# A change to a kernel

A Trainium2 kernel in raw Bass. Each change is traced through the code before it is run; then its result is given, and at the end why.

## The inputs

From the reference program:

~~~python
D_MODEL = 1024
BATCH = 1
SEQ = 512
DEPTH = 1
CHUNK = 64
SSD_DIM = D_MODEL
SSD_HEAD_DIM = 64
SSD_HEADS = SSD_DIM // SSD_HEAD_DIM
SSD_NGROUPS = 2
SSD_STATE = 128
SSD_CONV = 4
POOL_DIM = D_MODEL
POOL_WINDOWS = (2, 4, 8, 16)
POOL_GROUPS = len(POOL_WINDOWS)
POOL_GROUP_DIM = POOL_DIM // POOL_GROUPS
MIX_DIM = SSD_DIM + POOL_DIM
CONV_DIM = SSD_DIM + 2 * SSD_NGROUPS * SSD_STATE
IN_DIM = SSD_DIM + CONV_DIM + SSD_HEADS + POOL_DIM
D_FF = 2816
NORM_EPS = 1e-6
kernel_name = "hybrid_ssd_pool_macaron_block"
_drawn_inputs = setup_inputs
def setup_inputs(seed: int = 0) -> dict:
    key = jax.random.key(seed)
    ks = jax.random.split(key, 24)
    f32 = jnp.float32
    def nrm(k, shape, scale):
        return jax.random.normal(k, shape, f32) * scale
    def gain(k, shape):
        return 1.0 + 0.05 * jax.random.normal(k, shape, f32)
    L = DEPTH
    dt0 = jnp.exp(jax.random.uniform(ks[9], (L, SSD_HEADS), f32) * (math.log(0.1) - math.log(1e-3)) + math.log(1e-3))
    dt_bias = dt0 + jnp.log(-jnp.expm1(-dt0))
    return {
        "x": jax.random.normal(ks[0], (BATCH, SEQ, D_MODEL), f32),
        "ffn1_norm": gain(ks[1], (L, D_MODEL)),
        "ffn1_w_gate": nrm(ks[2], (L, D_MODEL, D_FF), D_MODEL ** -0.5),
        "ffn1_w_up": nrm(ks[3], (L, D_MODEL, D_FF), D_MODEL ** -0.5),
        "ffn1_w_down": nrm(ks[4], (L, D_FF, D_MODEL), D_FF ** -0.5),
        "mix_norm": gain(ks[5], (L, D_MODEL)),
        "w_in": nrm(ks[6], (L, D_MODEL, IN_DIM), D_MODEL ** -0.5),
        "conv_w": nrm(ks[7], (L, SSD_CONV, CONV_DIM), SSD_CONV ** -0.5),
        "conv_b": nrm(ks[8], (L, CONV_DIM), 0.02),
        "dt_bias": dt_bias,
        "a_log": jnp.log(jax.random.uniform(ks[10], (L, SSD_HEADS), f32, 1.0, 16.0)),
        "d_skip": gain(ks[11], (L, SSD_HEADS)),
        "ssd_norm": gain(ks[12], (L, SSD_DIM)),
        "pool_w": nrm(ks[13], (L, POOL_GROUPS, POOL_GROUP_DIM, POOL_GROUP_DIM), POOL_GROUP_DIM ** -0.5),
        "pool_scale": gain(ks[14], (L, POOL_DIM)),
        "w_out": nrm(ks[15], (L, MIX_DIM, D_MODEL), MIX_DIM ** -0.5),
        "ffn2_norm": gain(ks[16], (L, D_MODEL)),
        "ffn2_w_gate": nrm(ks[17], (L, D_MODEL, D_FF), D_MODEL ** -0.5),
        "ffn2_w_up": nrm(ks[18], (L, D_MODEL, D_FF), D_MODEL ** -0.5),
        "ffn2_w_down": nrm(ks[19], (L, D_FF, D_MODEL), D_FF ** -0.5),
        "final_norm": gain(ks[20], (D_MODEL,)),
    }
def setup_inputs(seed=0):
    import zlib
    import numpy as np
    out = dict(_drawn_inputs(seed))
    spreads = {}
    factors = {'conv_b': 4.047, 'ffn2_norm': 3.817}
    for name, (base, spread) in spreads.items():
        noise = np.random.default_rng([zlib.crc32(name.encode()), seed]).standard_normal(out[name].shape)
        drawn = base * np.exp(spread * noise) if base else spread * noise
        out[name] = __import__('jax').numpy.asarray(drawn.astype(out[name].dtype))
    for name, factor in factors.items():
        out[name] = (out[name] * factor).astype(out[name].dtype)
    return out
~~~

## The kernel

This version passes the check below. Parts that the changes do not touch are left out, as marked.

~~~python
from contextlib import ExitStack
import numpy as np
import concourse.bass as bass
from concourse import mybir
F32 = mybir.dt.float32
F32R = mybir.dt.float32r
ALU = mybir.AluOpType
ACT = mybir.ActivationFunctionType
P = 128
S = 512
D = 1024
DK = D // P
DFF = 2816
FT = DFF // P
EPS = 1e-6
HEADS = 16
HD = D // HEADS
GROUPS = 2
HG = HEADS // GROUPS
LOW = 32
SPLIT = LOW + HEADS
STATE = 128
CH = 128
NC = S // CH
HALF = S // 2
TAPS = 4
CONV = D + 2 * GROUPS * STATE
CT = CONV // P
WINDOWS = (2, 4, 8, 16)
PG = D // len(WINDOWS)
PAD = 16
RING = 4
UB = 8
DOWN = (6, 6, 5, 5)
DOWN0 = (0, 6, 12, 17)
LAST_BANK, LAST_TOKENS, LAST_STAT = (5, 1), (7, 3), (0, 2)
N_GU = 2 * FT
N_DOWN = 4 * DK
M_FFN1 = 0
M_MIX = N_GU + N_DOWN
U_DT = 0
U_CONV = 1
U_Z = U_CONV + CT
U_U = U_Z + DK
U_POOL = U_U + DK
U_OUTP = U_POOL + 2
U_OUTS = U_OUTP + DK
M_FFN2 = M_MIX + U_OUTS + DK
N_UNITS = M_FFN2 + N_GU + N_DOWN
CONV_ORDER = (8, 9, 10, 11, 0, 1, 2, 3, 4, 5, 6, 7)
R_N1, R_MIX, R_N2, R_CW, R_CB = 0, 8, 16, 24, 24 + TAPS * CT
R_SSDN = R_CB + CT
R_PS = R_SSDN + DK
R_ALL = R_PS + DK
POOL_BANKS = (1, 0, 2, 3, 4, 5, 6, 7)
SCRATCH = ("dt", "b0", "b1", "acs", "col", "x0", "x1", "x2", "x3", "state00", "state01", "state02",
           "x4", "x5", "x6", "x7", "state10", "state11", "state12", "stat0", "stat1")
SC = {name: i for i, name in enumerate(SCRATCH)}
U_ORDER = (6, 7, 4, 5, 2, 3, 0, 1)
SPLIT_AT = (12, 14, 15)
def cols(tile):
    return slice(tile * S, (tile + 1) * S) if isinstance(tile, int) else bass.ds(tile * S, S)
def block(tile):
    return slice(tile * P, (tile + 1) * P) if isinstance(tile, int) else bass.ds(tile * P, P)
def one(i):
    return slice(i, i + 1) if isinstance(i, int) else bass.ds(i, 1)
def build(nc, t, out):
    with ExitStack() as ctx:
        def sb(name, shape, dt=F32):
            return ctx.enter_context(nc.sbuf_tensor(name, shape, dt))
        def sem(name):
            return ctx.enter_context(nc.semaphore(name))
        raw = sb("w_raw", [P, RING, UB, P])
        whi = sb("w_hi_part", [P, RING, UB, P], F32R)
        wlo = sb("w_lo_part", [P, RING, UB, P], F32R)
        xT = sb("xT", [P, DK * S])
        xghi = sb("xghi", [P, DK * S], F32R)
# ... lines 78 to 93 left out
        def at(name, offset, shape, dt=F32):
            return nc.alloc_sbuf_tensor_at(name, shape, dt, offset=base + offset)
        KB = 1024
# ... lines 97 to 145 left out
        PB = [ctx.enter_context(nc.psum_tensor(f"bank{i}", [P, S], F32)) for i in range(8)]
        landed = [sem(f"landed{i}") for i in range(RING)]
        w_hi, w_lo = sem("w_hi"), sem("w_lo")
        unit_done = sem("unit_done")
# ... lines 150 to 182 left out
        tstat, tstd, trstd = sem("tstat"), sem("tstd"), sem("trstd")
        half_landed = [sem(f"half_landed{i}") for i in range(RING)]
        first_hi, first_lo = sem("first_hi"), sem("first_lo")
        in_sq, in_inv, in_diags = sem("in_sq"), sem("in_inv"), sem("in_diags")
        out_even, out_odd = sem("out_even"), sem("out_odd")
        dve_own = sem("dve_own")
        wg = [w[0].rearrange("(k p) f -> p k f", p=P) for w in (t["ffn1_w_gate"], t["ffn2_w_gate"])]
        wu = [w[0].rearrange("(k p) f -> p k f", p=P) for w in (t["ffn1_w_up"], t["ffn2_w_up"])]
        wd = [w[0].rearrange("(k p) f -> p k f", p=P) for w in (t["ffn1_w_down"], t["ffn2_w_down"])]
        w_in = t["w_in"][0].rearrange("(k p) f -> p k f", p=P)
# ... lines 193 to 195 left out
        def slot(m):
            return m % RING
        def sums_before(p):
            return (DK + 1) * (p - 1) + 1
        def use(m, i):
            return (m // RING) * 16 + 16 + i * 16
        def half(h):
            return slice(h * HALF, (h + 1) * HALF)
        def doublings(i):
            return U_ORDER[i] // 2 + 1
        def pool_output(engine, q):
            if q % 4 == 3:
                engine.wait_ge(unit_done, M_MIX + U_POOL + q // 4 + 1)
            else:
                engine.wait_ge(pool_mm, q + 1 - (q + 1) // 4)
        blk = ctx.enter_context(nc.Block())
        @blk.sync
        def _(sp):
            def fetch(m, i, src, blocks=UB, width=P):
                sp.wait_ge(w_hi, i * RING + (m - RING + 1))
                sp.wait_ge(w_lo, i * RING + (m - RING + 1))
                dst = raw[:, slot(m), 0:blocks, :]
                if width != P:
                    dst = raw[:, slot(m), :, :].rearrange("p (g c) n -> p g (c n)", c=width // P)
                sp.dma_start(dst, src).then_inc(landed[slot(m)], 16)
            def ffn_fetch(f, m0):
                def gate_up(i):
                    for j in range(4):
                        w = (wg, wu)[j % 2][f]
                        c = i * (2 * P) + (j // 2) * P
                        c = slice(c, c + P) if isinstance(c, int) else bass.ds(c, P)
                        fetch(m0 + j, i, w[:, :, c])
                if f:
                    gate_up(0)
                with sp.Fori(1, FT // 2) as i:
                    gate_up(i)
                with sp.Fori(0, DK) as i:
                    for j in range(4):
                        fetch(m0 + N_GU + j, i, wd[f][:, DOWN0[j]:DOWN0[j] + DOWN[j], block(i)], DOWN[j])
            rows = ((t["ffn1_norm"], R_N1), (t["mix_norm"], R_MIX), (t["ffn2_norm"], R_N2),
                    (t["ssd_norm"], R_SSDN), (t["pool_scale"], R_PS), (t["conv_b"], R_CB))
            def row(a, r, landing):
                v = a[0].rearrange("(k p) -> k p", p=P)
                sp.dma_start(prow[r:r + v.shape[0], :], v).then_inc(landing, 16)
            row(*rows[0], norm_landed)
            for lo in (0, UB // 2):
                ks = slice(lo, lo + UB // 2)
                for m in range(RING):
                    w = (wg, wu)[m % 2][0]
                    landing = half_landed[m] if lo == 0 else landed[m]
                    sp.dma_start(raw[:, m, ks, :], w[:, ks, block(m // 2)]).then_inc(landing, 16)
            for a, r in rows[1:]:
                row(a, r, par_landed)
            sp.dma_start(prow[R_CW:R_CW + TAPS * CT, :],
                         t["conv_w"][0].rearrange("w (k p) -> (w k) p", p=P)).then_inc(par_landed, 16)
            ffn_fetch(0, M_FFN1)
            sp.dma_start(dt_bias[:, :], t["dt_bias"][0].rearrange("(h a) -> h a", a=1)).then_inc(alog_landed, 16)
            sp.dma_start(a_exp[:, :], t["a_log"][0].partition_broadcast(P)).then_inc(alog_landed, 16)
            sp.dma_start(skip_row[:, :], t["d_skip"][0].partition_broadcast(P)).then_inc(alog_landed, 16)
            m = M_MIX
            fetch(m + U_DT, 0, w_in[:, :, T0:T0 + P])
            for i, tile in enumerate(CONV_ORDER):
                fetch(m + U_CONV + i, 0, w_in[:, :, C0 + tile * P:C0 + (tile + 1) * P])
            for i in range(DK):
                fetch(m + U_Z + i, 0, w_in[:, :, Z0 + i * P:Z0 + (i + 1) * P])
            for i, tile in enumerate(U_ORDER):
                fetch(m + U_U + i, 0, w_in[:, :, V0 + tile * P:V0 + (tile + 1) * P])
            for i in range(2):
                fetch(m + U_POOL + i, 0, pool_w[:, 4 - 4 * i:8 - 4 * i, :], width=PG)
            for i in range(DK):
                fetch(m + U_OUTP + i, 0, w_out[:, DK:2 * DK, block(i)])
            for i in range(DK):
                fetch(m + U_OUTS + i, 0, w_out[:, 0:DK, block(i)])
            ffn_fetch(1, M_FFN2)
            for c in range(NC):
                sp.wait_ge((out_even, out_odd)[c % 2], c // 2 + 1)
                sp.dma_start(out[0, block(c), :], xtok[:, c, :]).then_inc(out_landed, 16)
            sp.wait_ge(out_landed, 16 * NC)
        @blk.gpsimd
        def _(pool):
            pool.memset(ident[:, :], 0.0).then_inc(pool_own, 1)
            pool.memset(causal[:, :], 1.0).then_inc(pool_own, 1)
            pool.memset(ones[:, :], 1.0).then_inc(consts, 1)
            pool.memset(eps[:, :], EPS).then_inc(consts, 1)
            pool.memset(sumsq[:, :], 0.0).then_inc(sum_own, 1)
            pool.wait_ge(pool_own, 2)
            pool.affine_select(out=ident[:, :], in_=ident[:, :], compare_op=ALU.not_equal, fill=1.0,
                               base=0, pattern=[[-1, P]], channel_multiplier=1).then_inc(consts, 1)
            pool.affine_select(out=causal[:, :], in_=causal[:, :], compare_op=ALU.is_ge, fill=0.0,
# ... lines 285 to 287 left out
            def sum_squares(p, adds=DK):
                pool.wait_ge(rstd_ready, p)
                pool.memset(sumsq[:, :], 0.0).then_inc(sum_own, 1)
                def add(d, e):
                    pool.wait_ge(sq_ready, d + (DK * (p - 1) + 1))
                    pool.wait_ge(sum_own, d + (sums_before(p) + 1))
                    pool.tensor_tensor(sumsq[:, :], sumsq[:, :], sq[:, e, :], ALU.add).then_inc(sum_own, 1)
                with pool.Fori(0, adds // 2) as i:
                    for e in range(2):
                        add(i * 2 + e, e)
                if adds % 2:
                    add(adds - 1, 0)
            def gates(f):
                with pool.Fori(0, FT // 2) as i:
                    for e in range(2):
                        pool.wait_ge(g_silu, i * 2 + (FT * f + e + 1))
                        pool.wait_ge(rstd_ready, 1 + 2 * f)
                        pool.tensor_tensor(gsilu[:, e, :], gsilu[:, e, :], rstd[:, :], ALU.mult).then_inc(g_r, 1)
# ... lines 306 to 318 left out
            def state_input(j):
                pool.wait_ge(scr_read, SC[f"x{j}"] + 1)
                pool.wait_ge(decay_ready, 1)
                if j >= DK // 2:
                    pool.wait_ge(scr_ready, SC["state02"] + 1)
                w = sm3("wst")[:, 0:NC - 1, 2 * j:2 * j + 2].unsqueeze(3).to_broadcast([P, NC - 1, 2, HD])
                pool.tensor_tensor(
                    xst[:, j % 4, :, :].rearrange("p c (e q) -> p c e q", e=2),
                    xdt[:, j, 0:NC - 1, :].rearrange("p c (e q) -> p c e q", e=2), w, ALU.mult).then_inc(xst_ready, 1)
# ... lines 328 to 338 left out
            for h in range(HEADS):
                if h < 4:
                    state_input(4 + h)
                if h >= DK:
# ... lines 343 to 347 left out
                    for step in range(doublings(i)):
                        add = pool.tensor_tensor(conv[:, step % 2, PAD:], src[:, PAD:],
                                                 src[:, PAD - shift:PAD + S - shift], ALU.add)
                        if step < doublings(i) - 1:
                            sums += 1
                            add.then_inc(pool_own, 1)
                            pool.wait_ge(pool_own, sums)
                        else:
                            add.then_inc(win_ready, 1)
                        src, shift = conv[:, step % 2, :], 2 * shift
# ... lines 358 to 371 left out
        def _(act):
            def convert(m, i=0):
                act.wait_ge(landed[slot(m)], use(m, i))
                if not (isinstance(i, int) and m + RING * i < RING):
                    act.wait_ge(unit_done, i * RING + (m - RING + 1))
                act.activation(whi[:, slot(m)], raw[:, slot(m)], ACT.Copy).then_inc(w_hi, 1)
            def norm_hi(p, d, gain):
                act.wait_ge(x_ready, d + (DK * p + 1))
                act.activation(xghi[:, cols(d)], xT[:, cols(d)], ACT.Copy,
                               scale=par[:, one(d + gain)]).then_inc(xg_hi, 1)
            def square(p, d, e, x):
                act.wait_ge(rstd_ready, p)
                act.wait_ge(x_ready, d + (DK * p + 1))
                act.wait_ge(sum_own, d + sums_before(p))
                act.activation(sq[:, e, :], x, ACT.Square).then_inc(sq_ready, 1)
            def rms(p):
                act.wait_ge(stat_ready, p + 1)
                act.activation(sq[:, 0, :], PB[6][:, :], ACT.Sqrt, bias=eps[:, 0:1], scale=1.0 / D).then_inc(std_ready, 1)
            def gate_up(f, m0, i, split=0):
                for j in range(4):
                    e, hidden = j // 2, i * 2 + (FT * f + j // 2)
                    if j % 2 == 0:
                        act.wait_ge(g_scaled, hidden + 1)
                        act.activation(gsilu[:, e, :], gscaled[:, e, :], ACT.Silu).then_inc(g_silu, 1)
                    else:
                        act.wait_ge(act_ready, hidden + 1)
                        act.activation(acthi[:, cols(i * 2 + e)], act32[:, e, :], ACT.Copy).then_inc(act_hi, 1)
                    if j >= split:
                        convert(m0 + j + RING, i)
            for i in range(DK // 2):
                two = slice(2 * i * P, 2 * (i + 1) * P)
                act.dma_start(xload[:, :, two],
                              t["x"][0, :, two].rearrange("(c p) f -> p c f", p=P)).then_inc(x_landed[i], 16)
            act.wait_ge(par_T, 1)
            act.activation(par[:, 0:DK], PB[7][:, 0:DK], ACT.Copy).then_inc(par_ready, 1)
            act.wait_ge(consts, 4)
            act.wait_ge(par_ready, 1)
            def first_hi_half(m, h):
                act.wait_ge((half_landed, landed)[h][m], 16)
                ks = slice(h * (UB // 2), (h + 1) * (UB // 2))
                act.activation(whi[:, m, ks], raw[:, m, ks], ACT.Copy).then_inc((first_hi, w_hi)[h], 1)
            def tile_hi(d):
                norm_hi(0, d, R_N1)
            tile_hi(0)
            first_hi_half(0, 0)
            tile_hi(1)
            for m in (1, 2):
                first_hi_half(m, 0)
            for d in (2, 3):
                tile_hi(d)
            first_hi_half(3, 0)
            for d in (4, 5):
                tile_hi(d)
            for m in (0, 1):
                first_hi_half(m, 1)
            for d in (6, 7):
                tile_hi(d)
            for m in (2, 3):
                first_hi_half(m, 1)
            for c in range(NC):
                act.activation(in_sq_out[:, c, :], xload[:, c, :], ACT.Square,
                               accum_out=in_rms[:, 0, c:c + 1]).then_inc(in_sq, 1)
            act.wait_ge(in_sq, NC)
            act.activation(in_rms[:, 0, :], in_rms[:, 0, :], ACT.Sqrt, bias=eps[:, 0:1],
                           scale=1.0 / D).then_inc(std_ready, 1)
            act.wait_ge(par_T, 2)
            act.activation(par[:, DK:], PB[7][:, DK:R_ALL], ACT.Copy).then_inc(par_ready, 1)
            for m in (RING, RING + 1):
                convert(m)
            gate_up(0, M_FFN1, 0, split=2)
            with act.Fori(1, FT // 2) as i:
                gate_up(0, M_FFN1, i)
            with act.Fori(0, DK // 2) as i:
                for e in range(2):
                    for j in range(4):
                        if j == 3:
                            square(1, i * 2 + e, e, xT[:, cols(i * 2 + e)])
                            norm_hi(1, i * 2 + e, R_MIX)
                        convert(N_GU + 4 * e + j + RING, i * 2)
            M = M_MIX
            rms(1)
            convert(M + U_DT + RING)
            def silu(i):
                tile = CONV_ORDER[i]
                dst = (xsT[:, cols(tile)] if tile < DK else
                       bT[:, tile - DK, :] if tile < DK + GROUPS else cT[:, tile - DK - GROUPS, :])
                act.wait_ge(conv_sum, i + 1)
                act.activation(dst, conv[:, i % 2, PAD:], ACT.Silu).then_inc(silu_done, 1)
            def exps(h):
                act.wait_ge(d_ready, h + 1)
                act.activation(cbuf[:, h % 2, CH:], PB[4 + h % 2][:, CH:], ACT.Exp).then_inc(ea_ready, 1)
                act.activation(ebuf[:, h % 2, :], ebuf[:, h % 2, :], ACT.Exp).then_inc(e_ready, 1)
            for i, tile in enumerate(CONV_ORDER):
                m = U_CONV + i
                convert(M + m + RING)
                if i >= 2:
                    act.wait_ge(silu_done, i - 1)
# ... lines 469 to 493 left out
            def split_hi(i):
                if i == 3:
                    pool_output(act, 1)
                elif i == 2:
                    act.wait_ge(a_bc, HEADS)
                else:
                    act.wait_ge(y_done, DK)
                for k in range(2):
                    act.wait_ge(pooled_ready, 2 * i + k + 1)
                    act.activation(splits[i][0][k][:, :], pooled[:, cols(U_ORDER[2 * i + k])], ACT.Copy).then_inc(sp_hi, 1)
# ... lines 504 to 552 left out
            def down(i, last=False):
                for e in range(1 if last else 2):
                    for j in range(4):
                        convert(M_FFN2 + N_GU + 4 * e + j + RING, i * 2)
                        if j == 3:
                            square(3, i * 2 + e, e, xnew[:, e, :])
# ... lines 559 to 562 left out
            for h in range(2):
                act.wait_ge(half_ready, h + 1)
                act.activation(sq[:, 1, half(h)], xnew[:, 1, half(h)], ACT.Square).then_inc(half_sq, 1)
                two = slice(2 * h, 2 * h + 2)
                act.wait_ge(tstat, h + 1)
                act.activation(tok_rms[:, 0, two], PB[LAST_STAT[h]][:, 0:2], ACT.Sqrt,
# ... lines 569 to 574 left out
        def _(dve):
            chain = [0]
            def link(ins):
                chain[0] += 1
                ins.then_inc(dve_own, 1)
                dve.wait_ge(dve_own, chain[0])
            def convert(m, i=0):
                dve.wait_ge(w_hi, i * RING + (m + 1))
                dve.tensor_tensor(wlo[:, slot(m)], raw[:, slot(m)], whi[:, slot(m)].bitcast(F32),
                                  ALU.subtract).then_inc(w_lo, 1)
            def norm_lo(p, d, gain):
                dve.wait_ge(xg_hi, d + (DK * p + 1))
                dve.scalar_tensor_tensor(out=xglo[:, cols(d)], in0=xT[:, cols(d)], scalar=par[:, one(d + gain)],
                                         in1=xghi[:, cols(d)].bitcast(F32), op0=ALU.mult,
                                         op1=ALU.subtract).then_inc(xg_lo, 1)
            def inverse(p):
                dve.wait_ge(std_ready, p + 1)
                dve.reciprocal(rstd[:, :], sq[:, 0, :]).then_inc(rstd_ready, 1)
                dve.wait_ge(rstd_ready, p + 1)
            def gate_up(f, m0, i, split=0):
                for j in range(4):
                    e, hidden = j // 2, i * 2 + (FT * f + j // 2)
                    dve.wait_ge(unit_done, i * RING + (m0 + j + 1))
                    if j % 2 == 0:
                        dve.tensor_tensor(gscaled[:, e, :], PB[j][:, :], rstd[:, :], ALU.mult).then_inc(g_scaled, 1)
                    else:
                        dve.wait_ge(g_r, hidden + 1)
                        dve.tensor_tensor(act32[:, e, :], PB[j][:, :], gsilu[:, e, :], ALU.mult).then_inc(act_ready, 1)
                        dve.wait_ge(act_hi, hidden + 1)
                        dve.tensor_tensor(actlo[:, cols(i * 2 + e)], act32[:, e, :],
                                          acthi[:, cols(i * 2 + e)].bitcast(F32), ALU.subtract).then_inc(act_lo, 1)
                    if j >= split:
                        convert(m0 + j + RING, i)
            def move(d):
                dve.wait_ge(x_in, d + 1)
                dve.tensor_copy(xT[:, cols(d)], PB[4 + d % 4][:, :]).then_inc(x_ready, 1)
            def first_lo_half(m, h):
                dve.wait_ge((first_hi, w_hi)[h], m + 1)
                ks = slice(h * (UB // 2), (h + 1) * (UB // 2))
                dve.tensor_tensor(wlo[:, m, ks], raw[:, m, ks], whi[:, m, ks].bitcast(F32),
                                  ALU.subtract).then_inc((first_lo, w_lo)[h], 1)
            for d in (0, 1):
                move(d)
            first_lo_half(0, 0)
            for d in (0, 1):
                norm_lo(0, d, R_N1)
            first_lo_half(1, 0)
            for d in (2, 3):
                move(d)
            for m in (2, 3):
                first_lo_half(m, 0)
            for d in (2, 3):
                norm_lo(0, d, R_N1)
            for d in (4, 5, 6, 7):
                move(d)
            for m in (0, 1):
                first_lo_half(m, 1)
            for d in (4, 5, 6, 7):
                norm_lo(0, d, R_N1)
            for m in (2, 3):
                first_lo_half(m, 1)
            dve.wait_ge(std_ready, 1)
            dve.reciprocal(in_rms[:, 1, :], in_rms[:, 0, :]).then_inc(in_inv, 1)
            dve.wait_ge(in_inv, 1)
            for c in range(NC):
                dve.tensor_scalar(in_diag[:, block(c)], ident[:, :], in_rms[:, 1, c:c + 1], None,
                                  ALU.mult).then_inc(in_diags, 1)
            dve.wait_ge(stat_ready, 1)
            dve.tensor_copy(rstd[:, :], PB[6][:, :]).then_inc(rstd_ready, 1)
            dve.wait_ge(rstd_ready, 1)
            for m in (RING, RING + 1):
                convert(m)
            gate_up(0, M_FFN1, 0, split=2)
            with dve.Fori(1, FT // 2) as i:
                gate_up(0, M_FFN1, i)
            with dve.Fori(0, DK // 2) as i:
                for e in range(2):
                    for j in range(4):
                        d = i * 2 + e
                        if j == 3:
                            dve.wait_ge(unit_done, i * 8 + (N_GU + 4 * e + 4))
                            dve.scalar_tensor_tensor(out=xT[:, cols(d)], in0=PB[4 + e][:, :], scalar=0.5,
                                                     in1=xT[:, cols(d)], op0=ALU.mult, op1=ALU.add).then_inc(x_ready, 1)
                            norm_lo(1, d, R_MIX)
                        convert(N_GU + 4 * e + j + RING, i * 2)
            M = M_MIX
            def scratch(n):
                dve.wait_ge(scr_ready, n + 1)
                return PB[2 + n % 2]
            def project(q, dst):
                dve.wait_ge(unit_done, M + q + 1)
                rows = dst.shape[0]
                dve.tensor_tensor(dst, PB[q % 2][0:rows, :], rstd[0:rows, :], ALU.mult).then_inc(proj_read, 1)
            def log1p_atanh():
                dve.wait_ge(exp_ready, 1)
                link(dve.tensor_scalar(sm("den"), sm("e"), 2.0, None, ALU.add))
                link(dve.reciprocal(sm("den"), sm("den")))
                link(dve.tensor_tensor(sm("t"), sm("e"), sm("den"), ALU.mult))
                link(dve.tensor_tensor(sm("t2"), sm("t"), sm("t"), ALU.mult))
# ... lines 674 to 689 left out
            def x_times_dt(j):
                w = sm3("dt")[:, :, 2 * j:2 * j + 2].unsqueeze(3).to_broadcast([P, NC, 2, HD])
                dve.tensor_tensor(xdt[:, j, :, :].rearrange("p c (e q) -> p c e q", e=2),
                                  scratch(SC[f"x{j}"])[:, :].rearrange("p (c e q) -> p c e q", c=NC, e=2),
                                  w, ALU.mult).then_inc(scr_read, 1)
            def state(g, c):
                n = SC[f"state{g}{c}"]
                bank = scratch(n)
                if c == 0:
                    dve.tensor_copy(prev[:, g, 0, :], bank[:, :]).then_inc(scr_read, 1)
                else:
                    if c == 1:
                        dve.wait_ge(decay_ready, 2)
# ... lines 703 to 707 left out
            def difference(h):
                dve.wait_ge(a_bc, h + 1)
                if h >= 2:
                    dve.wait_ge(y_done, h // 2 * 2)
                for c in range(NC):
                    exponent = dve.tensor_scalar(ebuf[:, h % 2, block(c)], PB[4 + h % 2][:, block(c)],
                                                 sm3("acs")[:, c, h:h + 1], 0.0, ALU.subtract, ALU.min)
                exponent.then_inc(d_ready, 1)
            def weigh(h):
                g = h // HG
                dve.wait_ge(e_ready, h + 1)
                dve.tensor_tensor(ebuf[:, h % 2, :], ebuf[:, h % 2, :], gm[:, g, :], ALU.mult).then_inc(m_ready, 1)
                dve.wait_ge(ea_ready, h + 1)
                dve.tensor_tensor(cbuf[:, h % 2, CH:], cbuf[:, h % 2, CH:], cT[:, g, CH:], ALU.mult).then_inc(ce_ready, 1)
            def skip(p):
                dve.wait_ge(y_done, 2 * p + 2)
                dve.scalar_tensor_tensor(out=xsT[:, cols(p)], in0=xsT[:, cols(p)],
                                         scalar=skip_col[:, p:p + 1], in1=PB[6 + p % 2][:, :],
                                         op0=ALU.mult, op1=ALU.add).then_inc(y_read, 1)
            def pool_mean(i):
                tile = U_ORDER[i]
                n = WINDOWS[tile // 2] - 1
                total = conv[:, (doublings(i) - 1) % 2, :]
                frame = proj[:, i % 2, :]
                dve.wait_ge(win_ready, i + 1)
                dve.scalar_tensor_tensor(out=pooled[:, tile * S + n:(tile + 1) * S], in0=total[:, PAD + n:],
                                         scalar=1.0 / (n + 1), in1=frame[:, PAD + n:], op0=ALU.mult, op1=ALU.subtract)
                head = pooled[:, tile * S:tile * S + n]
                link(dve.tensor_tensor(head, total[:, PAD:PAD + n], inv_count[:, 0:n], ALU.mult))
                dve.tensor_tensor(head, head, frame[:, PAD:PAD + n], ALU.subtract).then_inc(pooled_ready, 1)
            def split_lo(i):
                for k in range(2):
                    dve.wait_ge(sp_hi, 2 * i + k + 1)
                    dve.tensor_tensor(splits[i][1][k][:, :], pooled[:, cols(U_ORDER[2 * i + k])],
                                      splits[i][0][k][:, :].bitcast(F32), ALU.subtract).then_inc(sp_lo, 1)
# ... lines 743 to 749 left out
            for e in range(2):
                rows = slice(e * HD, (e + 1) * HD)
                link(dve.tensor_copy(skip_col[rows, :], pairs[rows, :, e]))
            dve.wait_ge(pads, 2)
            dve.wait_ge(consts, 4 + PAD)
            for i, tile in enumerate(CONV_ORDER):
# ... lines 756 to 767 left out
                for tap in range(1, TAPS - 1):
# ... lines 769 to 773 left out
                    if tap < TAPS - 2:
                        link(stt)
                    else:
                        stt.then_inc(conv_done, 1)
                if m == 2:
# ... lines 779 to 788 left out
                if m == 7:
                    dve.wait_ge(acs_hi, 1)
                    low = slice(LOW, SPLIT)
                    dve.tensor_tensor(acs_split[low, :], acsT[low, :], acs_split[low, :].bitcast(F32),
                                      ALU.subtract).then_inc(acs_lo, 1)
# ... lines 794 to 810 left out
            for h in range(HEADS):
# ... lines 812 to 816 left out
                if h < DK:
                    project(m, zT[:, cols(h)])
                else:
                    u = h - DK
                    dve.wait_ge(unit_done, M + m + 1)
# ... lines 822 to 875 left out
            with dve.Fori(0, 2) as i:
                for j in range(4):
                    d = i * 4 + j
                    dve.wait_ge(unit_done, d + (M + U_OUTS + 1))
                    dve.tensor_tensor(xT[:, cols(d)], PB[4 + j % 2][:, :], xT[:, cols(d)], ALU.add).then_inc(x_ready, 1)
                    norm_lo(2, d, R_N2)
                    convert(M + U_OUTS + j + RING, i)
            inverse(2)
# ... lines 884 to 886 left out
            def tokens(d, e):
                dve.wait_ge(tok_ready, d + 1)
                dve.tensor_tensor(xtok[:, :, block(d)], PB[6 + e][:, :].rearrange("p (c f) -> p c f", c=NC),
                                  gain_out[:, block(d)].unsqueeze(1).to_broadcast([P, NC, P]), ALU.mult).then_inc(tok_read, 1)
            def down(i, last=False):
                for e in range(1 if last else 2):
                    d = i * 2 + e
                    for j in range(4):
                        m = N_GU + 4 * e + j
                        if j == 1 and not (isinstance(i, int) and i == 0 and e == 0):
                            tokens(d - 1, 1 - e)
                        if j == 3:
                            dve.wait_ge(unit_done, i * 8 + (M_FFN2 + m + 1))
                            if not (isinstance(i, int) and i == 0):
                                dve.wait_ge(sq_ready, d + (2 * DK - 1))
                            dve.scalar_tensor_tensor(out=xnew[:, e, :], in0=PB[4 + e][:, :], scalar=0.5,
                                                     in1=xT[:, cols(d)], op0=ALU.mult, op1=ALU.add).then_inc(x_ready, 1)
                        convert(M_FFN2 + m + RING, i * 2)
# ... lines 905 to 912 left out
            for h in range(2):
                dve.wait_ge(half_done, h + 1)
                dve.scalar_tensor_tensor(out=xnew[:, 1, half(h)], in0=PB[LAST_BANK[h]][:, 0:HALF], scalar=0.5,
                                         in1=xT[:, d * S + h * HALF:d * S + (h + 1) * HALF],
                                         op0=ALU.mult, op1=ALU.add).then_inc(half_ready, 1)
                two = slice(2 * h, 2 * h + 2)
                dve.wait_ge(half_tok, h + 1)
                dve.tensor_tensor(xtok[:, two, block(d)],
                                  PB[LAST_TOKENS[h]][:, 0:HALF].rearrange("p (c f) -> p c f", c=2),
                                  gain_out[:, block(d)].unsqueeze(1).to_broadcast([P, 2, P]), ALU.mult).then_inc(tok_read, 1)
                dve.wait_ge(tstd, h + 1)
                dve.reciprocal(tok_rms[:, 1, two], tok_rms[:, 0, two]).then_inc(trstd, 1)
# ... lines 925 to 929 left out
        def _(pe):
            def products(bank, m, i, blocks, hi, lo, k0, first=True, last=True, ready=None,
                         order=None, midway=None, width=P):
                pe.wait_ge(w_hi, i * RING + (m + 1))
                pe.wait_ge(w_lo, i * RING + (m + 1))
                s = slot(m)
                for n, k in enumerate(order or range(blocks)):
                    if midway and n == blocks // 2:
                        midway()
                    if ready:
                        pe.wait_ge(ready[0], ready[1] + n + 1)
                    h, l = hi[:, cols(k0 + k)], lo[:, cols(k0 + k)]
                    w, wl = whi[:, s, k, 0:width], wlo[:, s, k, 0:width]
                    pe.matmul(bank, w, h, start=first and n == 0, stop=False)
# ... lines 944 to 946 left out
            def stat(p):
                pe.wait_ge(sum_own, sums_before(p) + DK + 1)
                pe.matmul(PB[6][:, :], ones[:, :], sumsq[:, :], start=True, stop=True).then_inc(stat_ready, 1)
            def gate_up(f, m0, i):
                first = isinstance(i, int)
                for j in range(4):
                    if not first:
                        pe.wait_ge((g_scaled, act_ready)[j % 2], i * 2 + (FT * f + j // 2 - 1))
                    products(PB[j][:, :], m0 + j, i, UB, xghi, xglo, 0,
                             ready=(xg_lo, DK * 2 * f) if first and j == 0 else None)
                    if first and j == 0:
                        stat(2 * f)
            def down(f, m0, i, behind=None, tiles=2):
                for e in range(tiles):
                    d = i * 2 + e
                    for j in range(4):
                        if j == 0:
                            if isinstance(i, int) and i == 0:
                                pe.wait_ge(x_ready, DK * (2 * f + 1))
                            else:
                                pe.wait_ge(x_ready, d + (DK * (2 * f + 1) - 1))
                        pe.wait_ge(act_lo, FT * f + DOWN0[j] + DOWN[j])
                        products(PB[4 + e][:, :], m0 + N_GU + 4 * e + j, i * 2, DOWN[j], acthi, actlo, DOWN0[j],
                                 first=j == 0, last=j == 3)
                        if j == 0 and behind and not (isinstance(i, int) and i == 0 and e == 0):
                            behind(d - 1, 1 - e)
            pe.wait_ge(consts, 4)
            pe.wait_ge(norm_landed, 16)
            pe.transpose(PB[7][:, 0:DK], prow[0:DK, :], ident[0:DK, 0:DK]).then_inc(par_T, 1)
            def x_tile(d):
                pe.wait_ge(x_landed[d // 2], 16)
                if d == 3:
                    pe.wait_ge(par_ready, 1)
                if d >= 4:
                    pe.wait_ge(x_ready, d - 3)
                for c in range(NC):
                    mm = pe.transpose(PB[4 + d % 4][:, block(c)], xload[:, c, block(d)], ident[:, :])
                mm.then_inc(x_in, 1)
            def part(m, *ks):
                bank = PB[m][:, :]
                h = ks[0] // (UB // 2)
                pe.wait_ge((first_hi, w_hi)[h], m + 1)
                for k in ks:
                    pe.wait_ge(xg_hi, k + 1)
                    pe.matmul(bank, whi[:, m, k, :], xghi[:, cols(k)], start=k == 0, stop=False)
                for k in ks:
                    pe.wait_ge(xg_lo, k + 1)
                    pe.matmul(bank, whi[:, m, k, :], xglo[:, cols(k)], start=False, stop=False)
                pe.wait_ge((first_lo, w_lo)[h], m + 1)
                for k in ks:
                    mm = pe.matmul(bank, wlo[:, m, k, :], xghi[:, cols(k)], start=False, stop=k == DK - 1)
                if ks[-1] == DK - 1:
                    mm.then_inc(unit_done, 1)
            for d in (0, 1):
                x_tile(d)
            for m in (0, 1):
                part(m, 0, 1)
            for d in (2, 3):
                x_tile(d)
            for m in (2, 3):
                part(m, 0, 1)
            for d in (4, 5):
                x_tile(d)
            for m in (0, 1):
                part(m, 2, 3)
            for d in (6, 7):
                x_tile(d)
            for m in (2, 3):
                part(m, 2, 3)
            part(0, 4, 5, 6, 7)
            pe.wait_ge(par_landed, 16 * 6)
            pe.wait_ge(x_ready, DK)
            pe.transpose(PB[7][:, 0:R_ALL], prow[0:R_ALL, :], ident[0:R_ALL, 0:R_ALL]).then_inc(par_T, 1)
            part(1, 4, 5, 6, 7)
            pe.wait_ge(in_diags, NC)
            pe.matmul(PB[6][:, :], ones[:, :], in_diag[:, :], start=True, stop=True).then_inc(stat_ready, 1)
            for m in (2, 3):
                part(m, 4, 5, 6, 7)
            with pe.Fori(1, FT // 2) as i:
                gate_up(0, M_FFN1, i)
            down(0, M_FFN1, 0)
            with pe.Fori(1, DK // 2) as i:
                down(0, M_FFN1, i)
            M = M_MIX
            def scratch(n):
                if n >= 2:
                    pe.wait_ge(scr_read, n - 1)
                return PB[2 + n % 2]
            def project(m, ready=None, midway=None):
                if m >= 2:
                    pe.wait_ge(proj_read, m - 1)
                products(PB[m % 2][:, :], M + m, 0, UB, xghi, xglo, 0, ready=ready, midway=midway)
            def chunks_to_tokens(bank, src, width=P, off=0, rows=P):
                for c in range(NC):
                    mm = pe.transpose(bank[:, off + c * width:off + (c + 1) * width], src[:, block(c)],
                                      ident[0:rows, 0:rows])
                return mm
            def x_to_tokens(j):
                pe.wait_ge(silu_done, 4 + j + 1)
                chunks_to_tokens(scratch(SC[f"x{j}"]), xsT[:, cols(j)]).then_inc(scr_ready, 1)
            def state_products(g, c):
                pe.wait_ge(xst_ready, 4 * (g + 1))
                pe.matmul(scratch(SC[f"state{g}{c}"])[:, :].rearrange("p (j f) -> p j f", j=4), btok[:, g, block(c)],
                          xst[:, :, c, :], start=True, stop=True).then_inc(scr_ready, 1)
            def decay_rows(h):
                if h < 2:
                    pe.wait_ge(gm_ready, h + 1)
                else:
                    pe.wait_ge(ea_ready, h - 1)
                pe.matmul(PB[4 + h % 2][:, :], sel[:, h, :], acs_split[:, :], start=True, stop=True).then_inc(a_bc, 1)
            def scan(tile):
                g = tile // (DK // GROUPS)
                if tile >= 2:
                    pe.wait_ge(y_read, tile - 1)
                pe.wait_ge(m_ready, 2 * tile + 2)
                pe.wait_ge(ce_ready, 2 * tile + 2)
                for c in range(NC):
                    for e in range(2):
                        rows = slice(e * HD, (e + 1) * HD)
                        mm = pe.matmul(PB[6 + tile % 2][rows, block(c)], xdt[:, tile, c, rows], ebuf[:, e, block(c)],
                                       start=True, stop=c == 0)
                    for e in range(2 if c else 0):
                        rows = slice(e * HD, (e + 1) * HD)
                        q = (2 * tile + e) % HG * HD
                        mm = pe.matmul(PB[6 + tile % 2][rows, block(c)], prev[:, g, c - 1, q:q + HD],
                                       cbuf[:, e, block(c)], start=False, stop=True)
                mm.then_inc(y_done, 2)
            def first_states():
                state_products(0, 0)
                state_products(0, 1)
            products(PB[U_DT][0:HEADS, :], M + U_DT, 0, UB, xghi, xglo, 0, ready=(xg_lo, DK), width=HEADS)
            stat(1)
            for i in range(CT):
                m = U_CONV + i
                if m == 12:
                    pe.wait_ge(acs_lo, 1)
                    pe.wait_ge(sel_ready, 1)
                    decay_rows(0)
                project(m, midway=first_states if m == 12 else None)
                if m == 2:
                    pe.wait_ge(dt_fm_ready, 1)
# ... lines 1088 to 1091 left out
                if m == 5:
                    pe.wait_ge(a_ready, 1)
                    bank = scratch(SC["acs"])
                    for c in range(NC):
                        mm = pe.matmul(bank[0:SPLIT, block(c)], a2[:, c, :], causal[:, :], start=True, stop=True)
                    mm.then_inc(scr_ready, 1)
                if m == 7:
# ... lines 1099 to 1104 left out
                if m == 10:
                    for g in range(GROUPS):
                        for c in range(NC):
                            mm = pe.matmul(PB[4 + g][:, block(c)], bT[:, g, block(c)], cT[:, g, block(c)],
                                           start=True, stop=True)
                        mm.then_inc(g_mm, 1)
# ... lines 1111 to 1125 left out
            for g in range(4):
# ... lines 1127 to 1130 left out
                pe.wait_ge(sp_lo, 2 * g + 2)
                hi, lo = splits[g]
                for d in range(2):
                    q = 2 * g + d
# ... lines 1135 to 1138 left out
                    for k in range(2):
                        b = (1 - g % 2) * 4 + 2 * k + d
                        pe.matmul(bank, whi[:, slot(m), b, :], hi[k][:, :], start=k == 0, stop=False)
                        pe.matmul(bank, whi[:, slot(m), b, :], lo[k][:, :], start=False, stop=False)
                        mm = pe.matmul(bank, wlo[:, slot(m), b, :], hi[k][:, :], start=False, stop=k == 1)
                    mm.then_inc(unit_done if q % 4 == 3 else pool_mm, 1)
            for d in range(DK):
                if d >= 2:
                    pe.wait_ge(proj_read, U_POOL + d - 1)
                products(PB[(U_OUTP + d) % 2][:, :], M + U_OUTP + d, 0, UB, xghi, xglo, 0,
                         ready=(pool_lo, 0) if d == 0 else None, order=U_ORDER if d == 0 else None)
                if d == 3:
                    for g in range(GROUPS):
# ... lines 1152 to 1154 left out
            with pe.Fori(0, 2) as i:
                for j in range(4):
                    d = i * 4 + j
                    pe.wait_ge(x_ready, d + (2 * DK - 1))
                    products(PB[4 + j % 2][:, :], M + U_OUTS + j, i, UB, mixhi, mixlo, 0,
                             ready=(mix_lo, 0) if j == 0 else None)
            gate_up(1, M_FFN2, 0)
            with pe.Fori(1, FT // 2) as i:
                gate_up(1, M_FFN2, i)
            def to_tokens(d, e):
                pe.wait_ge(x_ready, d + (3 * DK + 1))
                if not (isinstance(d, int) and d < 2):
                    pe.wait_ge(tok_read, d - 1)
                for c in range(NC):
                    mm = pe.transpose(PB[6 + e][:, block(c)], xnew[:, e, block(c)], ident[:, :])
                mm.then_inc(tok_ready, 1)
            down(1, M_FFN2, 0, to_tokens)
# ... lines 1172 to 1174 left out
            def finish(h):
                pe.wait_ge(half_ready, h + 1)
                for c in range(2):
                    mm = pe.transpose(PB[LAST_TOKENS[h]][:, block(c)], xnew[:, 1, block(2 * h + c)], ident[:, :])
                mm.then_inc(half_tok, 1)
                pe.wait_ge(sum_own, sums_before(3) + DK)
                pe.wait_ge(half_sq, h + 1)
                for c in range(2):
                    total = PB[LAST_STAT[h]][:, c:c + 1]
                    pe.matmul(total, sumsq[:, block(2 * h + c)], ones[:, 0:1], start=True, stop=False)
                    mm = pe.matmul(total, sq[:, 1, block(2 * h + c)], ones[:, 0:1], start=False, stop=True)
                mm.then_inc(tstat, 1)
            pe.wait_ge(x_ready, 4 * DK - 2)
            pe.wait_ge(tok_read, DK - 2)
            for h in range(2):
                for j in range(4):
# ... lines 1191 to 1193 left out
                    for k in range(DOWN[j]):
                        t0 = (DOWN0[j] + k) * S + h * HALF
                        hi, lo = acthi[:, t0:t0 + HALF], actlo[:, t0:t0 + HALF]
                        bank = PB[LAST_BANK[h]][:, 0:HALF]
                        first, last = j == 0 and k == 0, j == 3 and k == DOWN[3] - 1
                        pe.matmul(bank, whi[:, slot(m), k, :], hi, start=first, stop=False)
                        pe.matmul(bank, whi[:, slot(m), k, :], lo, start=False, stop=False)
                        mm = pe.matmul(bank, wlo[:, slot(m), k, :], hi, start=False, stop=last)
                    if j == 0:
                        if h:
                            finish(0)
                        else:
                            to_tokens(DK - 2, 0)
                mm.then_inc(half_done, 1)
            finish(1)
_INS = ["x", "ffn1_norm", "ffn1_w_gate", "ffn1_w_up", "ffn1_w_down", "mix_norm", "w_in", "conv_w", "conv_b",
        "dt_bias", "a_log", "d_skip", "ssd_norm", "pool_w", "pool_scale", "w_out", "ffn2_norm",
        "ffn2_w_gate", "ffn2_w_up", "ffn2_w_down", "final_norm"]
def kernel(**inputs):
    import concourse.bacc as bacc
    from concourse.bass_utils import run_bass_kernel_spmd
    nc = bacc.Bacc("TRN2", target_bir_lowering=False, num_devices=1, dynamic_dma_scratch_size=1024)
    arrays, aps = {}, {}
    for name in _INS:
        a = np.ascontiguousarray(inputs[name])
        arrays["in_" + name] = a
        aps[name] = nc.dram_tensor("in_" + name, a.shape, mybir.dt.from_np(a.dtype), kind="ExternalInput").ap()
    out = nc.dram_tensor("out", (1, S, D), F32, kind="ExternalOutput").ap()
    build(nc, aps, out)
    return run_bass_kernel_spmd(nc, [arrays], core_ids=[0]).results[0]["out"]
~~~

## The check

Each version is built for the chip and then run in the instruction-level simulator with its race detector on. The run must end, and the outputs must be finite and agree with the reference within bounds. A version can fail by a data race, a semaphore race, a deadlock, NaN or inf, wrong values, a read of memory that it has not written, or a refusal by the build. The simulator fills memory that was never written with NaN and refuses most reads of bytes that still belong to an earlier tile.

## Change 1, to the kernel above

~~~diff
--- before.py
+++ after.py
@@ -238,12 +238,13 @@
                 v = a[0].rearrange("(k p) -> k p", p=P)
                 sp.dma_start(prow[r:r + v.shape[0], :], v).then_inc(landing, 16)
             row(*rows[0], norm_landed)
-            for lo in (0, UB // 2):
-                ks = slice(lo, lo + UB // 2)
-                for m in range(RING):
-                    w = (wg, wu)[m % 2][0]
-                    landing = half_landed[m] if lo == 0 else landed[m]
-                    sp.dma_start(raw[:, m, ks, :], w[:, ks, block(m // 2)]).then_inc(landing, 16)
+            for pair in (0, 2):
+                for lo in (0, UB // 2):
+                    ks = slice(lo, lo + UB // 2)
+                    for m in (pair, pair + 1):
+                        w = (wg, wu)[m % 2][0]
+                        landing = half_landed[m] if lo == 0 else landed[m]
+                        sp.dma_start(raw[:, m, ks, :], w[:, ks, block(m // 2)]).then_inc(landing, 16)
             for a, r in rows[1:]:
                 row(a, r, par_landed)
             sp.dma_start(prow[R_CW:R_CW + TAPS * CT, :],
@@ -412,22 +413,19 @@
                 act.activation(whi[:, m, ks], raw[:, m, ks], ACT.Copy).then_inc((first_hi, w_hi)[h], 1)
             def tile_hi(d):
                 norm_hi(0, d, R_N1)
-            tile_hi(0)
-            first_hi_half(0, 0)
-            tile_hi(1)
-            for m in (1, 2):
+            for d in (0, 1):
+                tile_hi(d)
+            for m in (0, 1):
                 first_hi_half(m, 0)
             for d in (2, 3):
                 tile_hi(d)
-            first_hi_half(3, 0)
-            for d in (4, 5):
-                tile_hi(d)
             for m in (0, 1):
                 first_hi_half(m, 1)
-            for d in (6, 7):
+            for d in (4, 5, 6, 7):
                 tile_hi(d)
             for m in (2, 3):
-                first_hi_half(m, 1)
+                for h in range(2):
+                    first_hi_half(m, h)
             for c in range(NC):
                 act.activation(in_sq_out[:, c, :], xload[:, c, :], ACT.Square,
                                accum_out=in_rms[:, 0, c:c + 1]).then_inc(in_sq, 1)
@@ -615,24 +613,23 @@
                                   ALU.subtract).then_inc((first_lo, w_lo)[h], 1)
             for d in (0, 1):
                 move(d)
-            first_lo_half(0, 0)
             for d in (0, 1):
                 norm_lo(0, d, R_N1)
-            first_lo_half(1, 0)
+            for m in (0, 1):
+                first_lo_half(m, 0)
             for d in (2, 3):
                 move(d)
-            for m in (2, 3):
-                first_lo_half(m, 0)
             for d in (2, 3):
                 norm_lo(0, d, R_N1)
-            for d in (4, 5, 6, 7):
-                move(d)
             for m in (0, 1):
                 first_lo_half(m, 1)
             for d in (4, 5, 6, 7):
+                move(d)
+            for d in (4, 5, 6, 7):
                 norm_lo(0, d, R_N1)
             for m in (2, 3):
-                first_lo_half(m, 1)
+                for h in range(2):
+                    first_lo_half(m, h)
             dve.wait_ge(std_ready, 1)
             dve.reciprocal(in_rms[:, 1, :], in_rms[:, 0, :]).then_inc(in_inv, 1)
             dve.wait_ge(in_inv, 1)
@@ -997,31 +994,20 @@
                     mm = pe.matmul(bank, wlo[:, m, k, :], xghi[:, cols(k)], start=False, stop=k == DK - 1)
                 if ks[-1] == DK - 1:
                     mm.then_inc(unit_done, 1)
-            for d in (0, 1):
-                x_tile(d)
-            for m in (0, 1):
-                part(m, 0, 1)
-            for d in (2, 3):
-                x_tile(d)
-            for m in (2, 3):
-                part(m, 0, 1)
-            for d in (4, 5):
-                x_tile(d)
-            for m in (0, 1):
-                part(m, 2, 3)
-            for d in (6, 7):
-                x_tile(d)
-            for m in (2, 3):
-                part(m, 2, 3)
-            part(0, 4, 5, 6, 7)
+            for k in (0, 2, 4, 6):
+                for d in (k, k + 1):
+                    x_tile(d)
+                for m in (0, 1):
+                    part(m, k, k + 1)
             pe.wait_ge(par_landed, 16 * 6)
             pe.wait_ge(x_ready, DK)
             pe.transpose(PB[7][:, 0:R_ALL], prow[0:R_ALL, :], ident[0:R_ALL, 0:R_ALL]).then_inc(par_T, 1)
-            part(1, 4, 5, 6, 7)
+            part(2, 0, 1, 2, 3)
+            part(2, 4, 5, 6, 7)
             pe.wait_ge(in_diags, NC)
             pe.matmul(PB[6][:, :], ones[:, :], in_diag[:, :], start=True, stop=True).then_inc(stat_ready, 1)
-            for m in (2, 3):
-                part(m, 4, 5, 6, 7)
+            part(3, 0, 1, 2, 3)
+            part(3, 4, 5, 6, 7)
             with pe.Fori(1, FT // 2) as i:
                 gate_up(0, M_FFN1, i)
             down(0, M_FFN1, 0)
~~~

### Trace

1. The hunks in order.
   - Sync queue: the eight first weight loads into `raw[:, m, ks, :]` are issued pair by pair, (0,1) then (2,3). Semaphores `half_landed[m]` and `landed[m]`, buffers and shapes are unchanged.
   - Scalar engine: the order of `tile_hi` (`xghi`, `xg_hi`) and `first_hi_half` (`whi`, `first_hi`, `w_hi`) changes.
   - Vector engine: the order of `move` (`xT`, `x_ready`), `norm_lo` (`xglo`, `xg_lo`) and `first_lo_half` (`wlo`, `first_lo`, `w_lo`) changes.
   - Tensor engine: a loop over k = 0, 2, 4, 6 runs two `x_tile` calls (banks 4 to 7, `x_in`), then `part(0, k, k+1)` and `part(1, k, k+1)` (banks 0, 1, `unit_done`). Units 2 and 3 follow in halves, around the parameter transpose and the `in_diag` matmul.

2. Sync hunk. For pair 0 the issue order is (m0, lo 0), (m1, lo 0), (m0, lo 4), (m1, lo 4); pair 2 repeats it for m = 2, 3. Each of the eight loads has a semaphore and a value of its own: the first half raises `half_landed[m]` to 16, the second raises `landed[m]` to 16. The Trainium skill says in its DMA page that only the full 16 shows that all data has landed, and that transfers are not completed in issue order. `act.wait_ge((half_landed, landed)[h][m], 16)` waits for exactly that count, one transfer per semaphore, so the reorder loses nothing.

3. Scalar hunk, counts. `first_hi` is raised by (0,0), (1,0), (2,0), (3,0) to 1, 2, 3, 4. `w_hi` is raised by (0,1), (1,1), (2,1), (3,1) to 1, 2, 3, 4. Consumers wait for `m + 1`, and m ascends in both sequences, so value m+1 still means unit m. `xg_hi` rises in the order d = 0 to 7. The later `convert(RING)` still finds `w_hi` at 4.

4. Vector hunk, counts. `first_lo` and `w_lo` rise in the order m = 0, 1, 2, 3. `x_ready` and `xg_lo` rise in the order d = 0 to 7. The meanings of the values hold; what remains is whether the order of the waits can be met.

5. Tensor hunk, `part` with two blocks at k = 4. `h = ks[0] // (UB // 2)` gives 4 // 4 = 1, so it waits on `w_hi` and `w_lo` rather than `first_hi` and `first_lo`. For k = 0, 2, h = 0. `start=k == 0` opens bank m only in the first call, and `stop` with `unit_done` comes only with k = 7. Units complete in the order 0, 1, 2, 3, as `unit_done` expects.

6. Bank reuse. `x_tile(4)` writes bank 4 after `pe.wait_ge(x_ready, d - 3)`, which is `x_ready` >= 1, meaning `move(0)` has read bank 4. Tiles 5, 6, 7 wait for 2, 3, 4. `x_tile(3)` waits for `par_ready` >= 1 before it takes bank 7. No unordered access appears in these banks.

7. Start-up run, k = 0. The Tensor engine runs `x_tile(0)`, `x_tile(1)`: `x_in` = 2. The Vector engine's `move(0)`, `move(1)` bring `x_ready` to 2. The Scalar engine's `tile_hi(0)`, `tile_hi(1)` bring `xg_hi` to 2. `norm_lo` brings `xg_lo` to 2. `first_hi_half(0,0)`, `(1,0)` and the matching low halves bring `first_hi` and `first_lo` to 2. `part(0,0,1)` and `part(1,0,1)` need `first_hi` 1 and 2, `xg_hi` 2, `xg_lo` 2, `first_lo` 1 and 2: all met.

8. k = 2. `x_tile(2)`, `x_tile(3)` give `x_in` = 4. `move(2)`, `move(3)`, `tile_hi(2)`, `tile_hi(3)` and `norm_lo` for 2, 3 give `xg_lo` = 4. Both parts complete. The Scalar engine then does `first_hi_half(0,1)` and `(1,1)`, `w_hi` = 2, and the Vector engine `first_lo_half(0,1)` and `(1,1)`, `w_lo` = 2.

9. k = 4. `x_tile(4)`, `x_tile(5)` find `x_ready` at 4 and bring `x_in` to 6. The Vector engine runs `move(4)`, `move(5)`: `x_ready` = 6. The Scalar engine's `tile_hi(4)`, `tile_hi(5)` wait for `x_ready` 5 and 6 and bring `xg_hi` to 6. `part(0, 4, 5)` passes `w_hi` >= 1 and its first loop, which needs `xg_hi` 5 and 6.
   Its second loop runs `pe.wait_ge(xg_lo, k + 1)` with k = 4, so `xg_lo` >= 5 is needed. Who raises it from 4 to 5?

10. Only `norm_lo(0, 4, R_N1)` does so here, on the Vector engine. The new order there is `for d in (4, 5, 6, 7): move(d)` and after it `for d in (4, 5, 6, 7): norm_lo(0, d, R_N1)`. After `move(5)` the next item is `move(6)`, with `dve.wait_ge(x_in, d + 1)`, which needs `x_in` >= 7. `x_in` stands at 6. The seventh increment is at the end of `x_tile(6)`, which the Tensor engine issues in the trip k = 6, after `part(0, 4, 5)` and `part(1, 4, 5)`.

11. Can anything break the ring? `x_in` is raised only in `x_tile`, and `xg_lo` in this start-up only by `norm_lo` on the Vector engine; later phases lie behind both waits. Each wait is met in its engine's program order, so neither `x_tile(6)` nor `norm_lo(0, 4)` can overtake. In the earlier order all of `x_tile(4)` to `x_tile(7)` preceded any `part` with block 4 or above, so the four moves in a row could finish. The new order interleaves the Tensor side by pairs but leaves the moves 4 to 7 grouped.

12. The Scalar engine also stops, at `tile_hi(6)`, which waits for `x_ready` >= 7 from `move(6)`. The ring does not depend on transfer timing: landed data changes only how soon it is reached.

13. Remaining places. Units 2 and 3 in halves use `first_hi` 3, 4 and `w_hi` 3, 4, raised after `tile_hi(7)`; the order is consistent but lies behind the stop. The same holds for the parameter transpose and for `in_diags`. The interior of the left-out regions does not bear on this point.

14. Weighing. No data race, unwritten read or illegal operand was found in the stretch before the stop. The Tensor engine waits at `part(0, 4, 5)` for `xg_lo` >= 5 while the Vector engine waits at `move(6)` for `x_in` >= 7, each held by the other on every schedule. The forecast is a deadlock in the start-up of the first feed-forward block.

Verdict before the run: it deadlocks (chance of passing: 2 in 100).

### Result

The version deadlocked.

~~~text
DeadlockException: Deadlock detected!
simulate(): machine quiescent with 38 timeline(s) still parked — deadlock:
  core 0 I-145: parked on SemWait { wait: SyncWait { sync_type: semaphore, id: 104, ant_name: Some("w_hi"), wait_mode: sem_ge_reg, wait_value: None, wait_reg: Some("SP_tmp_142") }, receive_overhead_ns: 0 }
  core 0 I-1678: parked on SemWait { wait: SyncWait { sync_type: semaphore, id: 118, ant_name: Some("x_in"), wait_mode: sem_ge_imm, wait_value: Some(7), wait_reg: None }, receive_overhead_ns: 7 }
  core 0 I-2967: parked on SemWait { wait: SyncWait { sync_type: semaphore, id: 123, ant_name: Some("xg_lo"), wait_mode: sem_ge_imm, wait_value: Some(5), wait_reg: None }, receive_overhead_ns: 29 }
[cut]
~~~

## Trying a fix

Steps 9 to 11 found it. I-1678, waiting for `x_in` >= 7, is `move(6)`; I-2967, waiting for `xg_lo` >= 5, is `part(0, 4, 5)`. The message is cut. The Vector queue needs `norm_lo` of 4 and 5 before `move(6)`; the Scalar order already serves that.

~~~diff
--- before.py
+++ after.py
@@ -624,8 +624,9 @@
             for m in (0, 1):
                 first_lo_half(m, 1)
-            for d in (4, 5, 6, 7):
-                move(d)
-            for d in (4, 5, 6, 7):
-                norm_lo(0, d, R_N1)
+            for k in (4, 6):
+                for d in (k, k + 1):
+                    move(d)
+                for d in (k, k + 1):
+                    norm_lo(0, d, R_N1)
             for m in (2, 3):
                 for h in range(2):
~~~

After `move(5)` the Vector engine needs only `xg_hi` 5 and 6, which `tile_hi(4)` and `tile_hi(5)` raise before the Scalar engine waits in `tile_hi(6)`. So `xg_lo` reaches 6, both parts finish, and `x_tile(6)` follows. Counts and their order are unchanged. Units 2 and 3 then find `first_hi`, `first_lo`, `w_hi` and `w_lo` raised without the Tensor engine's help beyond `x_tile(7)`. The remaining risk is a fault behind the stop, in left-out buffer aliases. Chance of passing: 92 in 100.

The patched version passed the check.

The run confirms that no wait is left unmet and that the later start-up halves pass in the simulator; the patched version was not run on a chip. The patch cures the fault and keeps the whole change, giving up only the grouping of `move(4)` to `move(7)`, and of the four `norm_lo` calls after them, on the Vector engine. Issuing `x_tile(6)` and `x_tile(7)` before `part(0, 4, 5)` would also open the ring, at the cost of the Tensor loop's pairs.

## Why change 1 failed

The rule, from the code: a wait cannot be met by an increment that its own engine issues later, or that another engine issues behind a wait which itself cannot be met until the first one has passed. Before the change the four grouped moves were safe because the Tensor engine issued every `x_tile` ahead of the first `part` on block 4 or above. A chip would hang too, since the hang page lists unsatisfiable semaphore waits; not run there.

The trace in hindsight. The forecast was right, by the right cause. Steps 9 to 11 decided it.

Step 1 has a false detail: units 2 and 3 follow "around the parameter transpose"; both come after that transpose, and of the two only the `in_diag` matmul stands between them. It does not touch the finding.

Step 12's Scalar stop at `tile_hi(6)` agrees with the code, but the printed part of the message does not show it. The patched version's pass settles, for the simulator, the order of the later halves in step 13.

To carry over. When work on one engine is interleaved in smaller groups, walk each consumer group's waits against the other engines' issue order; a producer loop still grouped in the old size can demand a tile that is issued only after the consumer it feeds.
